# A change to a kernel

A Trainium2 kernel in Tile. Each change is traced through the code before it is run; then its result is given, and at the end why.

## The inputs

From the reference program:

~~~python
D_MODEL = 1024
BATCH = 1
SEQ = 256
DEPTH = 2
GRID_W = 64
CTX_LEN = 256
MIX_WIDTH = D_MODEL
FNET_WIDTH = MIX_WIDTH // 2
FNET_GROUPS = 4
FNET_GROUP_DIM = FNET_WIDTH // FNET_GROUPS
GLA_WIDTH = MIX_WIDTH - FNET_WIDTH
GLA_HEADS = 4
GLA_DV = GLA_WIDTH // GLA_HEADS
GLA_DK = GLA_DV // 2
GLA_QK = GLA_HEADS * GLA_DK
GATE_RANK = 16
GATE_NORMALIZER = 16.0
GLA_CHUNK = 64
D_FF = 2816
N_EXPERTS = 8
TOP_K = 2
EXPERT_FF = 3584
N_DENSE = (DEPTH + 1) // 2
N_MOE = DEPTH // 2
EPS = 1e-6
SPLIT_POINTS = (FNET_WIDTH,
                FNET_WIDTH + GLA_QK,
                FNET_WIDTH + 2 * GLA_QK,
                FNET_WIDTH + 2 * GLA_QK + GLA_WIDTH,
                FNET_WIDTH + 2 * GLA_QK + 2 * GLA_WIDTH,
                FNET_WIDTH + 2 * GLA_QK + 2 * GLA_WIDTH + GATE_RANK)
IN_WIDTH = FNET_WIDTH + 2 * GLA_QK + 2 * GLA_WIDTH + 2 * GATE_RANK
kernel_name = 'hybrid_fnet_gla_moe_dit'
_drawn_inputs = setup_inputs
def setup_inputs(seed: int = 0) -> dict:
    key = jax.random.key(seed)
    ks = jax.random.split(key, 26)
    nrm = lambda k, shape, s: jax.random.normal(k, shape, jnp.float32) * s
    D = D_MODEL
    return {
        'x': nrm(ks[0], (BATCH, SEQ, D), 1.0),
        'c': nrm(ks[1], (BATCH, D), 1.0),
        'ctx': nrm(ks[2], (BATCH, CTX_LEN, D), 1.0),
        'c_ctx': nrm(ks[3], (D,), 1.0),
        'w_mod': nrm(ks[4], (DEPTH, D, 6 * D), 0.5 * D ** -0.5),
        'b_mod': nrm(ks[5], (DEPTH, 6 * D), 0.02),
        'norm_mix_w': 1.0 + nrm(ks[6], (DEPTH, D), 0.02),
        'norm_ffn_w': 1.0 + nrm(ks[7], (DEPTH, D), 0.02),
        'w_in': nrm(ks[8], (DEPTH, D, IN_WIDTH), D ** -0.5),
        'w_gate_f': nrm(ks[9], (DEPTH, GATE_RANK, GLA_QK), GATE_RANK ** -0.5),
        'b_gate_f': nrm(ks[10], (DEPTH, GLA_QK), 0.5),
        'w_gate_b': nrm(ks[11], (DEPTH, GATE_RANK, GLA_QK), GATE_RANK ** -0.5),
        'b_gate_b': nrm(ks[12], (DEPTH, GLA_QK), 0.5),
        'gla_norm_w': 1.0 + nrm(ks[13], (DEPTH, GLA_DV), 0.02),
        'w_out': nrm(ks[14], (DEPTH, MIX_WIDTH, D), MIX_WIDTH ** -0.5),
        'ffn_w1': nrm(ks[15], (N_DENSE, D, D_FF), D ** -0.5),
        'ffn_w3': nrm(ks[16], (N_DENSE, D, D_FF), D ** -0.5),
        'ffn_w2': nrm(ks[17], (N_DENSE, D_FF, D), D_FF ** -0.5),
        'router_w': nrm(ks[18], (N_MOE, D, N_EXPERTS), D ** -0.5),
        'moe_w1': nrm(ks[19], (N_MOE, N_EXPERTS, D, EXPERT_FF), D ** -0.5),
        'moe_w3': nrm(ks[20], (N_MOE, N_EXPERTS, D, EXPERT_FF), D ** -0.5),
        'moe_w2': nrm(ks[21], (N_MOE, N_EXPERTS, EXPERT_FF, D), EXPERT_FF ** -0.5),
        'final_norm_w': 1.0 + nrm(ks[22], (D,), 0.02),
    }
def setup_inputs(seed=0):
    import zlib
    import numpy as np
    out = dict(_drawn_inputs(seed))
    spreads = {}
    factors = {'norm_mix_w': 4.62, 'norm_ffn_w': 3.311, 'gla_norm_w': 8.0, 'final_norm_w': 2.83}
    for name, (base, spread) in spreads.items():
        noise = np.random.default_rng([zlib.crc32(name.encode()), seed]).standard_normal(out[name].shape)
        drawn = base * np.exp(spread * noise) if base else spread * noise
        out[name] = __import__('jax').numpy.asarray(drawn.astype(out[name].dtype))
    for name, factor in factors.items():
        out[name] = (out[name] * factor).astype(out[name].dtype)
    return out
~~~

## The kernel

This version passes the check below. Parts that the changes do not touch are left out, as marked.

~~~python
import math
from contextlib import ExitStack
import numpy as np
import concourse.bass as bass
import concourse.tile as tile
from concourse import mybir
from concourse._compat import with_exitstack
F32 = mybir.dt.float32
F32R = mybir.dt.float32r
BF = mybir.dt.bfloat16
I32 = mybir.dt.int32
U32 = mybir.dt.uint32
AF = mybir.ActivationFunctionType
OP = mybir.AluOpType
PSUM = bass.MemoryType.PSUM
D = 1024
L = 256
KB = 8
DFF = 2816
NFB = DFF // 128
NE = 8
EFF = 3584
EPS = 1e-6
LEVELS = [1, 2, 4, 8, 16, 32, 64]
NRM, NHM, NLM, AHI, ALO = 11, 3, 2, 2, 1
LATER = 250
MA = 2
NHB = 4
TURNS = (128, 64, 128, 64, 128, 64, 128, 64)
# ... lines 30 to 35 stand in the diff
    ident = np.eye(128)
    tri1 = i[:, None] <= i[None, :]
    sq = np.stack([ident, np.ones((128, 128)), tri1], 1)
    masks = []
    for h in LEVELS:
        m = ((i[:, None] // (2 * h)) == (i[None, :] // (2 * h))) & ((i[:, None] // h) != (i[None, :] // h))
        masks.append(m)
    masks = np.stack(masks, 1).astype(np.int32)
    l = np.arange(L)
    ang = 2 * np.pi * ((l[:, None] * l[None, :]) % L) / L
    dl = np.concatenate([np.cos(ang), np.sin(ang)], 1).reshape(2, 128, 512).transpose(1, 0, 2)
    ang = 2 * np.pi * ((i[:, None] * i[None, :]) % 128) / 128
    s = 1.0 / math.sqrt(L * 128)
    dd = np.stack([np.cos(ang) * s, -np.sin(ang) * s], 1)
    f = np.float32
    i8 = np.arange(8)
    rt = np.concatenate([(i8[None, :] < i8[:, None]).reshape(-1), np.arange(1, 129), RANKS, TURNS, i8, 1024 * (i8 == 0)])
    return {
        "k_rt": np.ascontiguousarray(rt[None, :], f),
        "k_sq": np.ascontiguousarray(sq, f),
        "k_masks": np.ascontiguousarray(masks),
        "k_dl": np.ascontiguousarray(dl, f),
        "k_dd": np.ascontiguousarray(dd, f),
    }
@with_exitstack
def hybrid_kernel(ctx: ExitStack, tc: tile.TileContext, a: dict, out: bass.AP, dbg=None, upto="end"):
    nc = tc.nc
    dbg = dbg or {}
    def dump(name, src):
        if name in dbg:
            nc.sync.dma_start(dbg[name], src)
    consts = ctx.enter_context(tc.tile_pool(name="consts", bufs=1))
    modp = ctx.enter_context(tc.tile_pool(name="mods", bufs=1))
    ringp = ctx.enter_context(tc.tile_pool(name="rings", bufs=1, reuse_waits="tile"))
    turn = {"mraw": 0, "blk": 0}
    def ring(kind, i, dt):
        return ringp.tile([128, 4, 512], dt, name=f"{kind}{i}", tag=f"{kind}{i}")
    spots = [ring("rr", i, F32) for i in range(4)]
    def spot(i, n=1):
        return spots[i // 4][:, i % 4:i % 4 + n, :].rearrange("p a b -> p (a b)")
    def blk(dt=F32R):
        k = turn["blk"]
        turn["blk"] += 1
        if k % 2 == 0:
            turn["pair"] = ring("rb", k // 2 % 4, dt)
        assert turn["pair"].dtype == dt
        return turn["pair"][:, k % 2 * 2:k % 2 * 2 + 2]
    wp = ExitStack()
    cA = wp.enter_context(tc.tile_pool(name="constsA", bufs=1, reuse_waits="tile"))
# ... lines 85 to 87 left out
    def place_of(x, n, keep=False):
        if x in places:
            make, again = places[x].pop(0)
            if again and not keep:
                places[x].append((make, again - 1))
# ... lines 93 to 111 left out
    def split_unit(u, place=None):
        raw, shape = u
        with tc.high_priority():
            hi, lo = place or (place_of("hi", raw.shape[1]), place_of("lo", raw.shape[1]))
            ins = nc.scalar.activation(hi, raw, AF.Copy).ins
            behind(ins, W.pop("after", None))
            if place is None:
                W["last"] = ins
            nc.vector.tensor_tensor(lo, raw, hi.bitcast(F32), op=OP.subtract)
        return [x.rearrange("p (a b) -> p a b", a=shape[0]) for x in (hi, lo)]
    def wsrc(w2d, r0, nb, c0, cols):
        return w2d[r0:r0 + nb * 128, c0:c0 + cols].rearrange("(k p) c -> p k c", p=128)
    def mm3(ps, lh, ll, rh, rl, start, stop):
        nc.tensor.matmul(ps, lh, rh, start=start, stop=False)
        nc.tensor.matmul(ps, lh, rl, start=False, stop=False)
        nc.tensor.matmul(ps, ll, rh, start=False, stop=stop)
    tables = {"now": None, "load": None, "users": []}
    def behind(ins, other):
        if other is not None:
            tc.add_manual_dep(ins, other.name, mybir.DependencyInfo(mybir.DependencyClass.NoSync,
                                                                    mybir.DependencyReason.DATA))
    class InOrder:
        def __init__(self, engine):
            self.engine, self.last = engine, None
        def __getattr__(self, name):
            def call(*args, **kw):
                r = getattr(self.engine, name)(*args, **kw)
                behind(r.ins, self.last)
                self.last = r.ins
                return r
            return call
    dv, av = InOrder(nc.vector), InOrder(nc.scalar)
    def table_for(func):
        want = "silu_and_others" if func == AF.Silu else "natural_log_exp_and_others"
        if tables["load"] is None or tables["now"] != want:
# ... lines 147 to 150 left out
    def table_act(dst, src, func, **kw):
# ... lines 152 to 154 left out
        tables["users"].append(ins)
    def table_av(dst, src, func):
        table_for(func)
        ins = av.activation(dst, src, func).ins
        behind(ins, tables["load"])
        tables["users"].append(ins)
    cols = consts.tile([128, 56], F32, name="cols")
    nc.scalar.dma_start(cols, a["k_cols"])
# ... lines 163 to 168 left out
    ident, ones, tri1 = (sqc[:, j, :] for j in range(3))
# ... lines 170 to 178 left out
    pcol = cols[:, 16:50]
# ... lines 180 to 185 left out
        return ps0.tile([128, 512], F32, name="sc", tag="sc", bufs=4)
# ... lines 187 to 192 left out
    for s in range(2):
        xs = mx0.tile([128, 2, D], F32, name="xs", tag=("ul", "gs")[s])
        for t in range(2):
            xin.append(xs[:, t, :])
    def rstd_of(ss, pool, first=None):
        y = pool.tile([128, 1], F32, name="rsy", tag="rsy", bufs=4)
        v = pool.tile([128, 1], F32, name="rsv", tag="rsv", bufs=4)
        bias = epsc if first is None else first
# ... lines 201 to 207 left out
    def rstd_newton(ss, first, pool, i):
        v, w, y, t = (pool.tile([128, 1], F32, name=f"rn{j}", tag=f"rn{j}{i}") for j in range(4))
        nc.vector.scalar_tensor_tensor(v, ss, 1.0 / D, first, op0=OP.mult, op1=OP.add)
# ... lines 211 to 220 left out
    def norm_tile(xt, pool, bufs=2, junk=None):
        ss = cA.tile([128, 1], F32, name="ss", tag="ss", bufs=4)
        xn = xt if junk is not None else pool.tile([128, D], F32, name="xn", tag="xn", bufs=bufs)
        nc.scalar.activation(xn if junk is None else junk, xt, AF.Square, accum_out=ss)
# ... lines 225 to 227 left out
    def h_steps(xns, blks, acol, bcol, pool, tr, h32tag, off=0, mix=(0, 1)):
        for k2 in range(4):
            ps = tr([128, 512]).rearrange("p (j t) -> p j t", j=2)
            for j in range(2):
                kb = 2 * k2 + j
                for t in range(2):
                    nc.tensor.transpose(ps[:, j, t * 128:(t + 1) * 128],
                                        xns[t][:, kb * 128:(kb + 1) * 128], ident)
            for j in range(2):
# ... lines 237 to 245 left out
                else:
                    nc.scalar.activation(h32, ps[:, j, :], AF.Identity, scale=ak, bias=bk)
                    nc.scalar.activation(hi, h32, AF.Copy)
                W["dve"] = nc.vector.tensor_tensor(lo, h32, hi.bitcast(F32), op=OP.subtract).ins
            yield
    with tc.high_priority():
        table_act(cs, cols[:, 0:16], AF.Silu)
        nc.vector.tensor_copy(cst[:, :, 0:2], cs.rearrange("p (x k) -> p k x", x=2))
    nc.vector.tensor_copy(sel, ident.rearrange("p (c q) -> p c q", c=4)[:, :, 0:2])
# ... lines 255 to 264 left out
    for kb in range(KB):
# ... lines 266 to 276 left out
        if 0 < kb < 7:
            nc.tensor.matmul(idle, ident, raw[:, 0:512], start=True, stop=True)
    with tc.high_priority():
        nc.scalar.activation(rows[:, 0:256], mps[:, 0:256], AF.Copy)
# ... lines 281 to 301 left out
    def x_steps():
# ... lines 303 to 308 left out
        yield from h_first[1]
# ... lines 310 to 321 left out
    def mod_chunk(l, col, n_src, rows_out=None, cols_out=None):
        accs = []
        for x in range(n_src):
# ... lines 325 to 327 left out
            accs.append(acc)
# ... lines 329 to 338 left out
        for x in range(n_src):
            ps = small([128, 512])
            if rows_out is not None:
                nc.tensor.matmul(ps, ones, accs[x], start=True, stop=True)
                nc.scalar.activation(rows_out[x], ps, AF.Copy)
# ... lines 344 to 349 left out
    def g_mod(l, which, n_src):
        col = (2 if which == 1 else 5) * D
        if (l, which) == (1, 2):
            for hh in range(2):
                yield from mod_chunk(l, col + hh * 512, n_src, cols_out=[gcol[:, hh * 4:(hh + 1) * 4]])
# ... lines 355 to 357 left out
        for hh in range(2):
            yield from mod_chunk(l, col + hh * 512, n_src,
                                 rows_out=[g[:, hh * 512:(hh + 1) * 512] for g in gp[l, which]])
    def s_mod(l, which, n_src):
        mc = modp.tile([128, 2, 16], F32, name="modc", tag="modc", bufs=2)
        modc[l, which] = mc
        for ch in range(4):
            yield from mod_chunk(l, (0 if which == 0 else 3) * D + ch * 512, n_src,
                                 cols_out=[mc[:, x, ch * 4:(ch + 1) * 4] for x in range(n_src)])
    def pull(gen, n):
        for _ in range(n):
            if next(gen, StopIteration) is StopIteration:
# ... lines 370 to 373 left out
    def gate_weights(l, his, los):
        turn["mraw"] = 2
        raw = load_unit(wsrc(a["w_in"][l], 0, 8, L0, 32), (8, 32), ring="mraw")[0].rearrange("p (k d c) -> p k d c", k=8, d=2)
        for i in range(2):
# ... lines 378 to 380 left out
            flat = gin[i].rearrange("p k g c -> p (k g c)")
            with tc.high_priority():
                nc.scalar.activation(his[i], flat, AF.Copy)
                nc.vector.tensor_tensor(los[i], flat, his[i].bitcast(F32), op=OP.subtract)
        return [[x.rearrange("p (k c) -> p k c", k=4) for x in part] for part in (his, los)]
    def mixer(l, hb, mx, mxe, psp, cat, wl, h_next, mods):
        first = l == 0
        seqs = (0, 1) if first else (1,)
        coff = 0 if first else 256
# ... lines 390 to 393 left out
        def block(name, n, dt, tag=None):
            if first or n > 2:
# ... lines 396 to 405 left out
        def feat(c0, ncol, s0, sink):
            n = 512 - s0 * 256
            nb = ncol // 128
            ps = [psp.tile([128, 512], F32, name="mm", tag="mm", bufs=4) for _ in range(nb)]
            for qd in range(2):
                hi, lo = split_unit(load_unit(wsrc(w, qd * 512, 4, c0, ncol), (4, ncol)))
                for c in range(nb):
# ... lines 413 to 419 left out
        def gates_keys(seqs=(0, 1)):
# ... lines 421 to 423 left out
            if first:
                pull(h_next, 1)
            for s in range(2):
# ... lines 427 to 435 left out
                nc.scalar.activation(lfl[:, ts], ps[0][:, ts], AF.Identity, bias=cols[:, 50:51])
                for c in range(2):
                    for i in (0, nch[s] - 1):
                        nc.scalar.activation(ch[s][:, i, c * 256:(c + 1) * 256], ps[1 + c][:, ts], AF.Copy)
        def tok(c0, tiles, sink):
# ... lines 441 to 443 left out
            for qd in range(4):
                hi, lo = split_unit(load_unit(wsrc(w, qd * 256, 2, c0, 512), (2, 512)))
# ... lines 446 to 456 left out
            return psp.tile([128, 512], F32, name="sc", tag="sc", bufs=4)
# ... lines 458 to 474 left out
        def pick(s, rows, i, o, n, h, step):
            base = ch[s][rows, i, o:o + 1]
            return bass.AP(tensor=base.tensor, offset=base.offset,
                           ap=[list(base.ap[0]), [2 * h, n // (2 * h)], [step * 512 + h, 2], [1, h]])
# ... lines 479 to 485 left out
        def gla():
# ... lines 487 to 507 left out
            for s in seqs:
# ... lines 509 to 513 left out
                for r in range(2):
                    nc.scalar.activation(A[s][r], P[r], AF.Copy, scale=2.0)
            yield
            for lv, h in enumerate(LEVELS):
                for s in range(2):
                    if s in seqs:
                        km = kms.pop() if kms else mx.tile([128, 512], F32, name="km", tag="km", bufs=2)
                        nc.scalar.activation(km, pick(s, slice(0, 128), 0, 0, 512, h, 3), AF.Copy)
# ... lines 522 to 528 left out
            def between(s):
# ... lines 530 to 532 left out
                for r in range(2):
                    nc.scalar.activation(X[s][r], P[r], AF.Copy)
            if first:
# ... lines 536 to 539 left out
            for dr in range(2):
                tp = bank()
                for c in range(2):
                    for t in range(2):
                        o = (c * 2 + t) * 128
                        nc.tensor.transpose(tp[:, o:o + 128], ch[0][:, dr * (nch[0] - 1), c * 256 + t * 128:c * 256 + (t + 1) * 128],
                                            ident)
                nc.scalar.activation(kt[dr].rearrange("p c t x -> p (c t x)"), tp, AF.Copy)
# ... lines 548 to 563 left out
            for s in seqs:
# ... lines 565 to 589 left out
                for r in range(2):
                    sqs.append(temp())
                    nc.scalar.activation(sqs[r], os_[r], AF.Square)
                yield
                for r in range(2):
                    rs = temp()
                    rss.append(rs)
# ... lines 597 to 602 left out
                for r in range(2):
# ... lines 604 to 608 left out
                    for j in range(2):
# ... lines 610 to 613 left out
                        nc.scalar.activation(hi, yj, AF.Copy)
                        nc.vector.tensor_tensor(lo, yj, hi.bitcast(F32), op=OP.subtract)
                yield
        def fourier():
            pend = None
            def along_group(s, g, vh, vl):
# ... lines 620 to 626 left out
                nc.scalar.activation(hi, p2, AF.Copy)
                nc.vector.tensor_tensor(lo, p2, hi.bitcast(F32), op=OP.subtract)
            for s in seqs:
                for g in range(4):
# ... lines 631 to 637 left out
                    nc.scalar.activation(vh, ps, AF.Copy)
# ... lines 639 to 645 left out
        s0 = 0 if first else 1
        def sink_q(c, ps):
            for s in seqs:
                nc.scalar.activation(q[s][:, c, :], ps[:, (s - sb) * 256:(s - sb + 1) * 256], AF.Copy, scale=0.125)
        def sink_v(t, ps):
            nc.scalar.activation(v[t // 2][:, t % 2, :], ps, AF.Copy)
        def sink_u(t, ps):
            t -= 2 * sb
            nc.scalar.activation(uh[:, t, :], ps, AF.Copy)
            nc.vector.tensor_tensor(ul[:, t, :], ps, uh[:, t, :].bitcast(F32), op=OP.subtract)
        def sink_g(c0):
            def f(c, ps):
                nc.scalar.activation(gs[:, :, c0 + c, :], ps.rearrange("p (s t) -> p s t", t=256), AF.Copy)
            return f
        G = gla()
        tl = (0, 1, 2, 3) if first else (2, 3)
        for i, _ in enumerate(gates_keys()):
            if i > (-1 if first else 1):
# ... lines 664 to 667 left out
        qgate.append(1)
# ... lines 669 to 671 left out
        vgate.append(1)
        for c0 in range(2):
            for _ in feat(G0 + c0 * 256, 256, s0, sink_g(2 * c0)):
                pull(G, 1)
                pull(mods, 1)
        gate.append(1)
# ... lines 678 to 690 left out
    def w_out(l, cat, seqs, psp, resid, gx, tmp, coff, half, step=None, last=None):
# ... lines 692 to 699 left out
        def add(ps, s, t, hh):
# ... lines 701 to 704 left out
            half(t, hh)
        for s in seqs:
            tiles = (2 * s, 2 * s + 1)
            for hh in range(2):
                pss = {t: psp.tile([128, 512], F32, name="mm", tag="mm", bufs=4) for t in tiles}
                if hh and last:
                    us = []
                    for qd in range(4):
                        us.append(unit(hh, qd, last["place"]() if qd == 3 else None))
                        if step:
                            step()
                        products(pss[tiles[0]], us[qd], tiles[0], qd)
                    add(pss[tiles[0]], s, tiles[0], hh)
                    for qd in range(4):
                        products(pss[tiles[1]], us[qd], tiles[1], qd)
                        if qd in last:
                            last[qd]()
                    add(pss[tiles[1]], s, tiles[1], hh)
                    continue
                for qd in range(4):
                    if step:
                        step()
                    u = unit(hh, qd)
                    if last:
                        last["split"](qd)
# ... lines 730 to 741 left out
    def constants():
# ... lines 743 to 746 left out
        behind(nc.scalar.activation(dl_h, dlr, AF.Copy).ins, W["act"])
        nc.vector.tensor_tensor(dl_l, dlr, dl_h.bitcast(F32), op=OP.subtract)
        nc.scalar.activation(dd_h, ddr, AF.Copy)
        nc.vector.tensor_tensor(dd_l, ddr, dd_h.bitcast(F32), op=OP.subtract)
    def mods0():
        yield from constants()
        yield from g_mod(0, 1, 2)
        yield from s_mod(0, 1, 2)
# ... lines 755 to 768 left out
        some = [hbp.tile([128, 2, 512], F32R, name="hbk") for _ in range(4)]
# ... lines 770 to 774 left out
    ff = tc.alloc_tile_pool(name="ff", bufs=1, side="right", reuse_waits="tile")
# ... lines 776 to 780 left out
    class Norms:
        def __init__(self, l, which, mc, pool, junk, tr=None, blks=None, off=(0, 256)):
            self.cols = lambda s: acols(l, which, mc, 1 - s)
            self.pool, self.junk, self.tr, self.blks, self.off = pool, junk, tr, blks, off
            self.ss, self.ys, self.gens = {}, {}, []
        def half(self, t, hh):
# ... lines 787 to 797 left out
        def start(self, s, pool=None, xns=None, **h32tag):
# ... lines 799 to 801 left out
            self.gens.append(h_steps(xns, self.blks, *self.cols(s), pool or self.pool, lambda sh: self.tr(sh),
                                     h32tag or {"tag": "h32", "bufs": 3}, off=self.off[s], mix=(0, 0, 1)))
        def step(self):
# ... lines 805 to 813 left out
    w_out(0, cat0, (0, 1), ps0, resid, gp[0, 1],
          lambda: ff.tile([128, 512], F32, name="tm", tag="tm", bufs=2), 0, n2.half, n2.step)
# ... lines 816 to 829 left out
    def mods1():
        yield from g_mod(0, 2, 2)
        yield from s_mod(1, 0, 2)
        yield from g_mod(1, 1, 1)
        yield from s_mod(1, 1, 1)
        yield from g_mod(1, 2, 1)
# ... lines 836 to 838 left out
    before = rt[:, 0:64].rearrange("p (e f) -> p e f", e=8)
    iota = rt[:, 64:192]
    ranks, rooms, names, ahead0 = (rt[:, 192 + 8 * i:200 + 8 * i] for i in range(4))
    rw = hbp.tile([128, KB, NE], F32, name="rw", bufs=1)
    nc.gpsimd.dma_start(rw, a["router_w"][0].rearrange("(k p) e -> p k e", p=128))
    rwa = hbp.tile([128, KB, NE], F32, name="rwa", bufs=1)
    lgb = hbp.tile([128, NE], F32, name="lgb", bufs=1)
    lg = hbp.tile([128, 2, NE], F32, name="lg", bufs=1)
# ... lines 847 to 858 left out
    def gated(p1, p3):
        sil = ff.tile([128, 512], F32, name="sil", tag="sil", bufs=2)
        table_act(sil, p1, AF.Silu)
        nc.vector.tensor_mul(sil, sil, p3)
        hb_ = blk()
        nc.scalar.activation(hb_[:, 0, :], sil, AF.Copy)
        nc.vector.tensor_tensor(hb_[:, 1, :], sil, hb_[:, 0, :].bitcast(F32), op=OP.subtract)
        return hb_
    groups = [(0, 8), (8, 8), (16, 6)]
    for gi, (f0, nf) in enumerate(groups):
        hT = []
        first = []
        if gi == 0:
            first = [(up_weights(f, n), up_bank()) for f, n in ((0, "ffn_w1"), (0, "ffn_w3"), (1, "ffn_w1"))]
            for w, p in first:
                up(p, w, CTX)
            while n2.step():
                pass
        for f in range(f0, f0 + nf):
            pp = []
            for n in ("ffn_w1", "ffn_w3"):
                if first:
                    w, p = first.pop(0)
# ... lines 882 to 885 left out
                pp.append(p)
            hT.append(gated(*pp))
            pull(m1, 2)
        last = gi == 2
        if last:
# ... lines 891 to 897 left out
            nc.vector.tensor_mul(rwa, rw, AXM[0][:, :, None].to_broadcast([128, KB, NE]))
            nc.vector.tensor_mul(rw, rw, AXM[1][:, :, None].to_broadcast([128, KB, NE]))
            nc.vector.tensor_reduce(lgb, rw.rearrange("p k e -> p e k"), axis=mybir.AxisListType.X, op=OP.add)
            lgbp = small(None)[:, :NE]
            nc.tensor.matmul(lgbp, ones, lgb, start=True, stop=True)
            nc.vector.tensor_copy(lgb, lgbp)
        for tiles in (((0, 1), (2, 3)) if last else ((0, 1, 2, 3),)):
            for hh in range(2):
                cc = slice(hh * 512, (hh + 1) * 512)
                pss = {t: psF.tile([128, 512], F32, name="y", tag="y", bufs=4) for t in tiles}
                for j0 in range(0, nf, 2):
                    if n1:
                        n1.step()
                    hi, lo = split_unit(load_unit(wsrc(a["ffn_w2"][0], (f0 + j0) * 128, 2, hh * 512, 512), (2, 512)))
                    for t in tiles:
                        ts = slice(t * 128, (t + 1) * 128)
                        for j in range(2):
                            mm3(pss[t], hT[j0 + j][:, 0, ts], hT[j0 + j][:, 1, ts], hi[:, j, :], lo[:, j, :],
                                j0 + j == 0, j0 + j == nf - 1)
                        if j0 + 2 == nf:
# ... lines 918 to 920 left out
                            if last:
                                n1.half(t, hh)
# ... lines 923 to 928 left out
    assert not n1.step()
# ... lines 930 to 939 left out
    ps1 = tc.alloc_tile_pool(name="ps1", bufs=1, space=PSUM, reuse_waits="tile")
    def small(shape):
        return ps1.tile([128, 512], F32, name="sc", tag="sc", bufs=4)
    cats1 = {}
    def cat1(kb):
        if kb not in cats1:
            pair = hbp.tile([128, 2, 2, 256], F32R, name="hbk")
            k0 = kb - kb % 2
            cats1.update({k0: pair[:, 0], k0 + 1: pair[:, 1]})
# ... lines 949 to 957 left out
    def logits(t, hh):
        if hh == 0:
            lgp[t] = small(None)[:, :NE]
        ps = small(None)
        for j in range(4):
            c0 = hh * 512 + j * 128
            nc.tensor.transpose(ps[:, j * 128:(j + 1) * 128], resid[t][:, c0:c0 + 128], ident)
        xT = mx1e()
        nc.scalar.activation(xT, ps, AF.Copy)
# ... lines 967 to 998 left out
    def gather_first(t):
        if t == 0:
            g0.extend(ps1.tile([128, 512], F32, name="g0", tag="mm", bufs=4) for _ in range(2))
# ... lines 1002 to 1005 left out
    def router_half(t, hh):
        nM.half(t, hh)
        routing.append(logits(t, hh))
# ... lines 1009 to 1016 left out
    def moe_up(wn, i, c0, cols, k0, nk):
        return load_unit(wsrc(expert(wn, i), k0 * 128, nk, c0, cols), (nk, cols))
# ... lines 1019 to 1023 left out
    held = dict(places)
    places.clear()
    def split_ahead(qd):
        i, part = qd // 2, slice(qd % 2 * 1024, (qd % 2 + 1) * 1024)
        W["after"] = W["last"]
# ... lines 1029 to 1068 left out
    mo = tc.alloc_tile_pool(name="moe", bufs=1, side="right", reuse_waits="tile")
    mb = tc.alloc_tile_pool(name="moeb", bufs=1, side="right", reuse_waits="tile")
# ... lines 1071 to 1075 left out
    HG = {0: tokens(0)}
# ... lines 1077 to 1087 left out
    hgh, hgl = HG[0]
    h32 = [mb.tile([128, 4, 128], F32, name="h32", tag="ys", bufs=2) for _ in range(2)]
    for turn_ in range(2):
        for eng in range(2):
            for j in range(4):
# ... lines 1093 to 1097 left out
                else:
                    W["after"] = av.activation(hgh[:, kb, :], pj, AF.Identity, scale=ak, bias=bk).ins
# ... lines 1100 to 1102 left out
    dv.tensor_mul(comb, comb, selm)
    dv.tensor_reduce(den, comb, axis=mybir.AxisListType.X, op=OP.add)
    dv.reciprocal(den, den)
    dv.tensor_mul(comb, comb, den[:, :, None].to_broadcast([128, 2, 8]))
    ps1.release()
    psM = ctx.enter_context(tc.tile_pool(name="psM", bufs=1, space=PSUM, reuse_waits="tile"))
    cntp = psM.tile([128, 512], F32, name="cntp", tag="sc", bufs=6 - NHB)[:, :16].rearrange("p (t e) -> p t e", t=2)
    ybank = psM.tile([128, 512], F32, name="y", tag="y", bufs=2)
    whole = modp.tile([128, 10], I32, name="whole")
    def scps():
        return psM.tile([128, 512], F32, name="sc", tag="sc", bufs=6 - NHB)
    acc = []
    turns = modp.tile([128, 6, 8], F32, name="turns")
    def plan():
        nc.tensor.matmul(cntp, ones, selm, start=True, stop=True)
        yield
        sc = [mo.tile([128, 6, 8, 8], F32, name="plan", tag="sil", bufs=2) for _ in range(2)]
        by, c1, c2 = sc[0], sc[1][:, 0], sc[1][:, 1]
        key, rk = sc[1][:, 2, 0], sc[1][:, 2, 1]
        src = sc[1][:, 3].rearrange("p a b -> p (a b)")[:, 0:48].rearrange("p (r e) -> p r e", r=6)
        dv.tensor_copy(src[:, 5], cntp[:, 0, :])
        dv.tensor_add(src[:, 5], src[:, 5], cntp[:, 1, :])
        dv.tensor_copy(src[:, 0:2], pm)
        dv.tensor_copy(src[:, 2:4], comb)
        dv.tensor_copy(src[:, 4], names)
        dv.tensor_add(key, src[:, 5], ahead0)
        yield
        ke, kf = key[:, :, None].to_broadcast([128, 8, 8]), key[:, None, :].to_broadcast([128, 8, 8])
        dv.tensor_tensor(c1, kf, ke, op=OP.is_gt)
        dv.tensor_tensor(c2, kf, ke, op=OP.is_equal)
        dv.tensor_mul(c2, c2, before)
        dv.tensor_add(c1, c1, c2)
        dv.tensor_reduce(rk, c1, axis=mybir.AxisListType.X, op=OP.add)
        yield
        dv.tensor_tensor(c1, rk[:, None, :].to_broadcast([128, 8, 8]), ranks[:, :, None].to_broadcast([128, 8, 8]),
                         op=OP.is_equal)
        for r in range(6):
            dv.tensor_mul(by[:, r], c1, src[:, r, None, :].to_broadcast([128, 8, 8]))
        dv.tensor_reduce(turns, by, axis=mybir.AxisListType.X, op=OP.add)
        yield
        dv.tensor_copy(whole[:, 0:8], turns[:, 4])
        dv.tensor_tensor(key, turns[:, 5], rooms, op=OP.subtract)
        dv.tensor_reduce(rk[:, 0:1], key, axis=mybir.AxisListType.X, op=OP.max)
        dv.tensor_reduce(rk[:, 1:2], src[:, 5], axis=mybir.AxisListType.X, op=OP.max)
        dv.tensor_scalar(rk[:, 0:1], rk[:, 0:1], 0.0, None, op0=OP.max)
        dv.tensor_copy(whole[:, 8:10], rk[:, 0:2])
    gates = []
    fws = []
    def expert_pass(base, rooms_of, number, PM, CB):
# ... lines 1152 to 1157 stand in the diff
            for t in range(2):
                dv.tensor_scalar(oh[:, t], iota, PM(t, e), nM.ys[2 + t], op0=OP.is_equal, op1=OP.mult)
            yield
            HG[e] = tokens(e)
            for k4 in range(2):
                ps = scps()
                for j in range(4):
                    kb = 4 * k4 + j
                    for t in range(2):
                        nc.tensor.matmul(ps[:, j * 128:(j + 1) * 128], resid[2 + t][:, kb * 128:(kb + 1) * 128],
                                         oh[:, t, :], start=(t == 0), stop=(t == 1))
                yield
                h32 = mb.tile([128, 4, 128], F32, name="h32", tag="ys", bufs=2)
                hgh, hgl = (x[:, 4 * k4:4 * k4 + 4, :] for x in HG[e])
                for j in range(4):
                    kb = 4 * k4 + j
                    av.activation(h32[:, j, :], ps[:, j * 128:(j + 1) * 128], AF.Identity,
                                  scale=AXM[0][:, kb:kb + 1], bias=AXM[1][:, kb:kb + 1])
                av.activation(hgh, h32, AF.Copy)
                yield
                dv.tensor_tensor(hgl, h32, hgh.bitcast(F32), op=OP.subtract)
        def gather_group(es):
            es = sorted(es, key=lambda e: rooms_of[e])
            starts, n = {}, 0
            for e in es:
                starts[e] = n
                n += rooms_of[e]
            i = es[0] // 4
            oh = (rxp, mo)[i].tile([128, 2, n], F32R, name="ohg", tag=f"ohg{i}")
            for e in es:
                cols_ = slice(starts[e], starts[e] + rooms_of[e])
                OH[e] = oh[:, :, cols_].bitcast(F32)
                for t in range(2):
                    dv.tensor_scalar(oh[:, t, cols_], iota[:, 0:rooms_of[e]], PM(t, e), None, op0=OP.is_equal)
            yield
            ns = sum(short(e) for e in es)
            hs = mb.tile([128, KB, ns, 64], F32, name="hgs", tag=f"hgs{i}")
            longs = [e for e in es if not short(e)]
            for k, e in enumerate(es[:ns]):
                HG[e] = hs[:, :, k, :]
            for e in longs:
                hg = mb.tile([128, 2, KB, 128], F32R, name="hg", tag=f"hg{e // 2 % 2}")
                HG[e] = hg[:, 0], hg[:, 1]
            for k2 in range(4):
                fc = slice(k2 * 256, (k2 + 1) * 256)
                xh, xl = (mb.tile([128, 2, 256], F32R, name=x, tag="ys", bufs=2) for x in ("xh", "xl"))
                for t in range(2):
                    av.activation(xh[:, t], resid[2 + t][:, fc], AF.Copy, scale=nM.ys[2 + t])
                    dv.scalar_tensor_tensor(xl[:, t], resid[2 + t][:, fc], nM.ys[2 + t], xh[:, t].bitcast(F32),
                                            op0=OP.mult, op1=OP.subtract)
                yield
                for j in range(2):
                    kb = 2 * k2 + j
                    jc = slice(j * 128, (j + 1) * 128)
                    ps = scps()
                    for x in (xh, xl):
                        for t in range(2):
                            nc.tensor.matmul(ps[:, :n], x[:, t, jc], oh[:, t, :], start=(x is xh and t == 0),
                                             stop=(x is xl and t == 1))
                    yield
                    ak, bk = AXM[0][:, kb:kb + 1], AXM[1][:, kb:kb + 1]
                    av.activation(hs[:, kb].rearrange("p a b -> p (a b)"), ps[:, :ns * 64], AF.Identity, scale=ak, bias=bk)
                    h32 = mo.tile([128, 2, 128], F32, name="h32", tag="oht")
                    for k, e in enumerate(longs):
                        pe_ = ps[:, starts[e]:starts[e] + 128]
                        av.activation(HG[e][0][:, kb, :], pe_, AF.Identity, scale=ak, bias=bk)
                        dv.tensor_scalar(h32[:, k], pe_, ak, bk, op0=OP.mult, op1=OP.add)
                        dv.tensor_tensor(HG[e][1][:, kb, :], h32[:, k], HG[e][0][:, kb, :].bitcast(F32), op=OP.subtract)
        def add_rows(e, hh, t, ps):
            if not acc:
                acc.append(mb.tile([128, 2, D], F32, name="macc", tag="macc"))
            to = acc[0][:, t, hh * 512:(hh + 1) * 512]
            if e == 0 and base == 0:
# ... lines 1231 to 1233 left out
            if e == NE - 1:
                squared(t, hh)
        def finish(e, y):
            oh = OH[e]
            gated = base > 0 or e == NE - 1
            ps = scps()
            for t in range(2):
                tc_ = slice(t * 128, (t + 1) * 128)
                if short(e):
                    for o in (0, 64):
                        nc.tensor.matmul(ps[o:o + 64, tc_], oh[:, t, :], ident, start=True, stop=True)
                else:
                    nc.tensor.transpose(ps[:, tc_], oh[:, t, :], ident)
            def high(hh):
                yh, yl = (mb.tile([128, 512], F32R, name=n, tag="ys", bufs=2) for n in ("yh", "yl"))
                av.activation(yh, y[hh], AF.Copy)
                return yh, yl
            if not gated and not short(e):
                yh, yl = high(0)
                yield
            oht = mo.tile([128, 256], F32 if gated or short(e) else F32R, name="oht", tag="oht")
            dv.tensor_scalar(oht, ps[:, 0:256], 0.0, None, op0=OP.is_gt)
            o = [oht[:, t * 128:(t + 1) * 128] for t in range(2)]
            if short(e):
                ys = mb.tile([128, 512], F32, name="yg", tag="ys", bufs=2)
                for hh in range(2):
# ... lines 1260 to 1262 left out
                    elif hh == 0:
                        av.activation(ys, y[0], AF.Copy)
                yield
                for t in range(2):
                    ps = [scps() for _ in range(2)]
# ... lines 1268 to 1275 left out
            if gated:
                yield
                for hh in range(2):
                    yh = mb.tile([128, 512], F32, name="yg", tag="ys", bufs=2)
                    dv.tensor_mul(yh, y[hh], gates[0][:, hh * 512:(hh + 1) * 512])
                    yield
                    ps = [scps() for _ in range(2)]
                    for t in range(2):
                        nc.tensor.matmul(ps[t], o[t], yh, start=True, stop=True)
                    for t in range(2):
                        add_rows(e, hh, t, ps[t])
                    yield
                return
            for hh in range(2):
                dv.tensor_tensor(yl, y[hh], yh.bitcast(F32), op=OP.subtract)
                if hh == 0:
                    yield
                else:
                    for t in range(2):
                        yield
                        add_rows(e, 0, t, ps[t])
                    yield
                ps = [scps() for _ in range(2)]
                for t in range(2):
                    nc.tensor.matmul(ps[t], o[t], yh, start=True, stop=False)
                    nc.tensor.matmul(ps[t], o[t], yl, start=False, stop=True)
                if hh == 0:
                    yh, yl = high(1)
                yield
            for t in range(2):
                add_rows(e, 1, t, ps[t])
                yield
        def gate_rows():
            if gates:
                return
            gates.append(place_of("raw", D, keep=True))
            for hh in range(2):
                dg = mb.tile([128, 4, 128], F32, name="dg", tag="ys", bufs=2)
                for j in range(4):
                    k = 4 * hh + j
                    dv.tensor_scalar(dg[:, j, :], ident, gcol[:, k:k + 1], None, op0=OP.mult)
                yield
                ps = scps()
                nc.tensor.matmul(ps, ones, dg.rearrange("p a b -> p (a b)"), start=True, stop=True)
                yield
                av.activation(gates[0][:, hh * 512:(hh + 1) * 512], ps, AF.Copy)
                yield
        def residual():
            for t in range(2):
                for cc in (slice(0, 512), slice(512, 1024)):
                    dv.tensor_mul(acc[0][:, t, cc], acc[0][:, t, cc], gates[0][:, cc])
                    yield
                    dv.tensor_add(acc[0][:, t, cc], acc[0][:, t, cc], resid[2 + t][:, cc])
                    yield
# ... lines 1330 to 1366 stand in the diff
            for b in range(cols // 512):
                ps = scps()
                for f in range(4):
                    i = 4 * b + f
                    o = i // step * (cols // 2) + i % step
                    nc.tensor.transpose(ps[:, f * 128:(f + 1) * 128], flat[:, o:o + 127 * step + 1:step], ident)
                yield
                ps4 = ps.rearrange("p (f s) -> p f s", f=4)
                hi, lo = (ht[:, x, 4 * b:4 * b + 4] for x in range(2))
                av.activation(hi, ps4, AF.Copy)
# ... lines 1377 to 1393 stand in the diff
                    bc = slice(b * 512, (b + 1) * 512)
                    for j in range(nk):
                        kb = k0 + j
                        nc.tensor.matmul(H[i][b], hgh[:, kb, :], hi[:, j, bc], start=(kb == 0), stop=False)
                        nc.tensor.matmul(H[i][b], hgh[:, kb, :], lo[:, j, bc], start=False, stop=False)
                    for j in range(nk):
                        kb = k0 + j
                        nc.tensor.matmul(H[i][b], hgl[:, kb, :], hi[:, j, bc], start=False, stop=(kb == 7))
# ... lines 1402 to 1410 stand in the diff
                ht = HT[e, c]
                for j in range(nj):
                    on, off = first and j == 0, last and j == nj - 1
                    for hh in range(2):
                        xc = slice(hh * 512, (hh + 1) * 512)
                        if short(e):
                            nc.tensor.matmul(Y[e][0][hh * 64:hh * 64 + 64], ht[:, j0 + j, half], hi[:, j, xc],
                                             start=on, stop=off)
                        else:
                            f = half * step + j0 + j
                            mm3(Y[e][hh], ht[:, 0, f, :], ht[:, 1, f, :], hi[:, j, xc], lo[:, j, xc], on, off)
                return then
            def load():
                r0 = c0 + half * (cols // 2)
                rows = expert("moe_w2", number(e))[r0:r0 + cols // 2].rearrange("(p s) d -> p s d", s=step)
# ... lines 1426 to 1453 stand in the diff
            for _ in gather(0):
                pass
        todo, his, ahead, todo_done = steps(), [], [], []
        def fill():
            while len(his) + len(ahead) < AHI:
                load, products, whole_ = next(todo, (None, None, None))
                if load is None:
                    if not todo_done:
                        todo_done.append(1)
                        fws.append(place_of("raw", D))
                        src = bass.AP(tensor=a["final_norm_w"].tensor, offset=a["final_norm_w"].offset,
                                      ap=[[0, 128], [1, D]])
                        behind(nc.sync.dma_start(fws[-1], src).ins, W["load"])
                    break
                u = units.pop(0) if units else load()
                if isinstance(u, tuple):
                    raw, shape = u
                    hi = None
                    if not whole_:
                        hi = place_of("hi", raw.shape[1])
                        with tc.high_priority():
                            behind(av.activation(hi, raw, AF.Copy).ins, W.pop("after", None))
                    u = raw, shape, hi
                his.append((u, products))
            while his and len(ahead) < ALO:
                u, products = his.pop(0)
                if isinstance(u, tuple):
                    raw, shape, hi = u
                    parts = [raw, raw]
                    if hi is not None:
                        lo = place_of("lo", raw.shape[1])
                        with tc.high_priority():
                            dv.tensor_tensor(lo, raw, hi.bitcast(F32), op=OP.subtract)
                        parts = [hi, lo]
                    u = [x.rearrange("p (a b) -> p a b", a=shape[0]) for x in parts]
                ahead.append((u, products))
        fill()
        while ahead:
            (hi, lo), products = ahead.pop(0)
            then = products(hi, lo)
            fill()
            while behind_work and not pull(behind_work[0], 1):
                behind_work.pop(0)
            if then:
                then()
            for g in chunks:
                next(g, None)
    ssf = modp.tile([128, 2, 2], F32, name="ssf")
# ... lines 1502 to 1511 left out
    def output():
        gens = [rstd_newton(ssf[:, t, 1:2], ssf[:, t, 0:1], modp, t) for t in range(2)]
        yf = list(zip(*gens))[-1]
        for hh in range(2):
            cc = slice(hh * 512, (hh + 1) * 512)
            for t in range(2):
# ... lines 1518 to 1520 left out
                else:
                    nc.scalar.activation(res[t][:, cc], res[t][:, cc], AF.Copy, scale=yf[t])
# ... lines 1523 to 1525 left out
    def number(e):
        if e not in kept:
            kept[e] = nc.values_load(whole[0:1, e:e + 1], engines=[SP], min_val=0, max_val=NE - 1,
                                     skip_runtime_bounds_check_because="a sum of 0 to 7, each once, times a one-hot row")
        return kept[e]
    def by_turn(t, e):
# ... lines 1532 to 1534 left out
    expert_pass(0, TURNS, number, by_turn,
                lambda t, e: comb[:, t, 0:1] if e == 0 else turns[:, 2 + t, e:e + 1])
    output()
    if upto != "nofb":
        for column, room, base in ((8, 0, 0), (9, 128, 128)):
            over = nc.values_load(whole[0:1, column:column + 1], min_val=0, max_val=256)
            with tc.If(over > room):
                tables.update(load=None, users=[])
                expert_pass(base, (128,) * NE, lambda e: e, by_number, lambda t, e: comb[:, t, e:e + 1])
# ... lines 1544 to 1546 left out
    mo.release()
# ... lines 1548 to 1551 left out
def kernel(**inputs):
    import concourse.bacc as bacc
    from concourse.bass_utils import run_bass_kernel_spmd
# ... lines 1555 to 1557 left out
    cols = np.concatenate([np.reshape(inputs[n], (-1, 128)) for n in
                           ("c", "c_ctx", "norm_mix_w", "norm_ffn_w", "gla_norm_w")] + [np.zeros((6, 128), np.float32)])
    cols[50, 16::32] = 1
    arrays["k_cols"] = np.ascontiguousarray(cols.T)
    gw = np.zeros((4, 32, 2, 128), np.float32)
    for g in range(4):
        d, half = "fb"[g // 2], slice(g % 2 * 128, g % 2 * 128 + 128)
        gw[g, :16] = np.swapaxes(inputs["w_gate_" + d][:, :, half], 0, 1)
        gw[g, 16] = inputs["b_gate_" + d][:, half]
# ... lines 1567 to 1574 left out
~~~

## The check

Each version is built for the chip and then run in the instruction-level simulator with its race detector on. The run must end, and the outputs must be finite and agree with the reference within bounds. A version can fail by a data race, a semaphore race, a deadlock, NaN or inf, wrong values, a read of memory that it has not written, or a refusal by the build. The simulator fills memory that was never written with NaN and refuses most reads of bytes that still belong to an earlier tile. Tile gives a tile its slot at its first write; tiles of one tag take their slots in the order in which the code first writes them, while other ready work may be reordered; a deadlock over slots is found when the kernel is built. The race detector takes semaphore waits and drains, with what follows from them, as order. Queue order serves between TensorE's matmuls and transposes, except in the row-tile case below; on another engine it does not order a compute instruction's write after an earlier compute instruction's read, whatever the distance. It also counts as data races, when nothing orders them, two engines on one PSUM bank and 32-partition quadrant, reads included; two matmuls from different row tiles of one tiling mode into one bank and quadrant; and two Pool instructions in which different Q7 cores both read or both write the same 16 partitions, the cores being counted from each operand's start partition. A wait on an engine's compute instruction covers its earlier compute instructions. Most reads of SBUF or PSUM bytes last written under another tensor's name are refused, padding included.

## Change 1, to the kernel above

~~~diff
--- before.py
+++ after.py
@@ -30,6 +30,8 @@
 LONG, SHORT = iter((0, 1, 2, 3)), iter((4, 5, 6, 7))
 RANKS = [next(LONG) if n == 128 else next(SHORT) for n in TURNS]
 CHUNKS = [(0, 1024), (1024, 1024), (2048, 1024), (3072, 512)]
+WIDE = [(0, 2048), (2048, 1536)]
+WIDE_END = [(0, 2048), (2048, 1024), (3072, 512)]
 U0, Q0, K0, V0, G0, L0 = 0, 512, 768, 1024, 1536, 2048
 def host_consts():
     i = np.arange(128)
@@ -1152,6 +1154,8 @@
         OH = {0: oh0}
         behind_work = []
         short = lambda e: rooms_of[e] == 64
+        def chunks_of(e):
+            return CHUNKS if not short(e) else WIDE_END if e == NE - 1 else WIDE
         def gather(e):
             OH[e] = (mo if e % 2 else rxp).tile([128, 2, 128], F32, name="oh", tag=f"ohg{1 if e % 2 else 0}")
             oh = OH[e]
@@ -1330,37 +1334,39 @@
         H, Y, HT, chunks = {}, {}, {}, []
         if base or PM is not by_turn:
             dv.last = av.last = None
+        def part_of(e, c, b):
+            return min(512, chunks_of(e)[c][1] // (2 if short(e) else 1) - 512 * b)
         def gate(e, c):
             HT[e, c] = sil = mo.tile([128, 2, 512], F32, name="sil", tag="sil", bufs=2)
-            n = min(512, CHUNKS[c][1] // (2 if short(e) else 1))
             for b, h in enumerate(H[0]):
+                n = part_of(e, c, b)
                 table_av(sil[:, b, :n], h[:, :n], AF.Silu)
         def chunk(e, c):
-            sil, cols = HT[e, c], CHUNKS[c][1]
+            sil, cols = HT[e, c], chunks_of(e)[c][1]
             step = cols // 256
-            n = min(512, cols // (2 if short(e) else 1))
             for b, h in enumerate(H[1]):
+                n = part_of(e, c, b)
                 dv.tensor_mul(sil[:, b, :n], sil[:, b, :n], h[:, :n])
-            if c == 2 and e == NE - 1 and base == 0:
-                behind_work.append(residual())
             if c == 2 and e + 1 < NE and PM is not by_turn:
                 behind_work.append(gather(e + 1))
             if e == NE - 1 and c == 1 and base == 0:
-                behind_work.append(gate_rows())
+                behind_work.extend([gate_rows(), residual()])
             if e == 0 and c == 0 and PM is by_turn:
                 behind_work.append(plan())
-            if PM is by_turn and (e, c) in ((0, 1), (3, 1)):
+            if PM is by_turn and (e, c) in ((0, 1), (3, 0)):
                 behind_work.append(gather_group(range(1, 4) if e == 0 else range(4, 8)))
             yield
             flat = sil.rearrange("p b c -> p (b c)")
             if short(e):
                 yield
-                ps = scps()
-                for j in range(step):
-                    nc.tensor.transpose(ps[:, j * 128:(j + 1) * 128], flat[:, j:cols // 2:step], ident)
-                yield
-                ht = mo.tile([128, 4, 2, 64], F32, name="hts", tag="ht", bufs=2)
-                av.activation(ht[:, :step].rearrange("p j h s -> p (j h s)"), ps[:, :step * 128], AF.Copy)
+                ht = mo.tile([128, 8, 2, 64], F32, name="hts", tag="ht", bufs=2)
+                for j0 in range(0, step, 4):
+                    ps = scps()
+                    n = min(4, step - j0)
+                    for j in range(n):
+                        nc.tensor.transpose(ps[:, j * 128:(j + 1) * 128], flat[:, j0 + j:cols // 2:step], ident)
+                    yield
+                    av.activation(ht[:, j0:j0 + n].rearrange("p j h s -> p (j h s)"), ps[:, :n * 128], AF.Copy)
                 HT[e, c] = ht
                 return
             ht = mo.tile([128, 2, 8, 128], F32R, name="ht", tag="ht", bufs=2)
@@ -1377,17 +1383,19 @@
                 dv.tensor_tensor(lo, ps4, hi.bitcast(F32), op=OP.subtract)
             HT[e, c] = ht
         def up(e, c, i, k0, nk, then):
-            c0, cols = CHUNKS[c]
+            c0, cols = chunks_of(e)[c]
             def products(hi, lo):
-                nb = 1 if short(e) else cols // 512
+                nb = -(-cols // (1024 if short(e) else 512))
                 if k0 == 0:
                     H[i] = [psM.tile([128, 512], F32, name="h", tag="h", bufs=NHB) for _ in range(nb)]
                 if short(e):
-                    n = cols // 2
                     for j in range(nk):
-                        for x in range(2):
-                            nc.tensor.matmul(H[i][0][x * 64:x * 64 + 64, :n], HG[e][:, k0 + j, :],
-                                             hi[:, j, x * n:(x + 1) * n], start=(k0 + j == 0), stop=(k0 + j == 7))
+                        for b in range(nb):
+                            n = part_of(e, c, b)
+                            for x in range(2):
+                                o = x * cols // 2 + 512 * b
+                                nc.tensor.matmul(H[i][b][x * 64:x * 64 + 64, :n], HG[e][:, k0 + j, :], hi[:, j, o:o + n],
+                                                 start=(k0 + j == 0), stop=(k0 + j == 7))
                     return then
                 hgh, hgl = HG[e]
                 for b in range(nb):
@@ -1402,9 +1410,9 @@
                 return then
             return (lambda: moe_up(("moe_w1", "moe_w3")[i], number(e), c0, cols, k0, nk)), products, short(e)
         def down(e, c, half, j0, nj, then):
-            c0, cols = CHUNKS[c]
+            c0, cols = chunks_of(e)[c]
             step = cols // 256
-            first, last = c == 0 and half == 0 and j0 == 0, c == len(CHUNKS) - 1 and half == 1 and j0 + nj == step
+            first, last = c == 0 and half == 0 and j0 == 0, c == len(chunks_of(e)) - 1 and half == 1 and j0 + nj == step
             def products(hi, lo):
                 if first:
                     Y[e] = [psM.tile([128, 512], F32, name="y", tag="y", bufs=2) for _ in range(1 if short(e) else 2)]
@@ -1426,28 +1434,28 @@
                 return load_unit(rows[:, j0:j0 + nj], (nj, D))
             return load, products, short(e)
         def downs(e, c, nj, then):
-            step = CHUNKS[c][1] // 256
+            step = chunks_of(e)[c][1] // 256
             for half in range(2):
                 for j0 in range(0, step, nj):
                     yield down(e, c, half, j0, nj, then if half and j0 + nj == step else None)
         def steps():
-            end = len(CHUNKS) - 1
+            end = [len(chunks_of(e)) - 1 for e in range(NE)]
             for e in range(NE):
-                for c, (c0, cols) in enumerate(CHUNKS):
-                    small_ = e == NE - 1 and c == end
+                for c, (c0, cols) in enumerate(chunks_of(e)):
+                    small_ = e == NE - 1 and c == end[e]
                     nk = (1024 if small_ else 2048) // cols
                     for i in range(2):
                         for k0 in range(0, KB, nk):
                             then = (lambda e=e, c=c: chunks.append(chunk(e, c))) if i else lambda e=e, c=c: gate(e, c)
                             yield up(e, c, i, k0, nk, then if k0 + nk == KB else None)
                     if e or c:
-                        prev = (e, c - 1) if c else (e - 1, end)
+                        prev = (e, c - 1) if c else (e - 1, end[e - 1])
                         yield from downs(*prev, 1 if small_ else 2, None if c else
                                          lambda p=e - 1: behind_work.append(finish(p, Y[p])))
             def finished():
                 for _ in finish(NE - 1, Y[NE - 1]):
                     pass
-            yield from downs(NE - 1, end, 1, finished)
+            yield from downs(NE - 1, end[NE - 1], 1, finished)
         if base:
             dv.tensor_scalar(pm, pm, -float(base), None, op0=OP.add)
         if PM is not by_turn:
~~~

### Trace

1. Diff, in order.
 - New constants `WIDE`, `WIDE_END`, and `chunks_of(e)`: long experts keep `CHUNKS`; short ones take two chunks, and expert 7 takes three.
 - `part_of`, `gate`, `chunk`: per-bank widths into `sil` (tag `sil`) from PSUM tag `h`.
 - `residual()` is queued with `gate_rows()` at (7,1); `gather_group(4..7)` is queued at (3,0).
 - Short transposes run in groups of up to 4 through tag `sc`; `hts` grows to 8 steps under tag `ht`.
 - `up`: `nb` banks per short half, new slices of `hi`.
 - `down`, `downs`, `steps`: `chunks_of` and a per-expert `end`.

2. Coverage. `TURNS` makes 1, 3, 5, 7 short. 2048+1536 = 3584 and 2048+1024+512 = 3584, both equal to `EFF`. The passes with `(128,) * NE` have no short expert, so `CHUNKS` serves them with `end` 3.

3. `up` for a short expert.
 - `nk = 2048 // cols`: cols 2048 gives 1, cols 1536 gives 1, cols 1024 gives 2, and the small last chunk gives `1024 // 512` = 2. All divide 8, so `k0 + nk == KB` is reached.
 - Banks: `-(-2048 // 1024)` = 2, 1536 gives 2, 1024 and 512 give 1.
 - Do the column slices cover 1536? `part_of` gives 512, then 768-512 = 256. `o = x * cols // 2 + 512 * b` gives 0, 512, 768, 1280, and 1280+256 = 1536. Exact, with no overlap.
 - Each output is at most 512 fp32, one bank.

4. Accumulation flags. For one bank, x=0 writes partitions 0-63 and x=1 writes 64-127. `start` is true only at k=0. The PSUM page of the Trainium skill says `first_mm` clears the bank on the quadrants written, so the halves do not clear each other, and the two values of `b` are separate banks. Both groups stay intact.

5. PSUM space. H[0] takes two `h` tiles and H[1] two; `bufs=NHB` is 4, as for a long 1024-column chunk. The next H[0] is first written after `gate` has read the old pair in code. With `sc` 2 and `y` 2 the total remains 8 banks.

6. Unwritten `sil` columns. With 1536 columns, bank 1 fills only flat 512..767. Does a transpose read beyond? `flat[:, j0 + j:cols // 2:step]` stops at 768 with step 6: 128 columns, the last below 768. For 2048: stop 1024, step 8, again 128. For 1024: 512 and 4; for 512: 256 and 2. Only written columns are read.

7. The transpose loop. Step 8: j0 = 0 and 4, n = 4 each. Step 6: n = 4, then `min(4, 6 - 4)` = 2, and the copy takes `ps[:, :256]` into `ht[:, 4:6]`. Steps 4 and 2 run once. `HT[e, c] = ht` comes after the last copy. `hts` is 8*2*64*4 = 4096 bytes per partition; the long `ht` of the same tag is 2*8*128*4 = 8192, so the slot does not grow.

8. `down`. For cols 1536, half 1: r0 = 2048+768, 768 rows viewed with s = 6, row p*6+s. The transpose put column p*6+j of half x at `ht[p, j, x]`, so rows and hidden units agree. nj = 2 divides 8 and 6; `last` tests `chunks_of(e)`, so the accumulation ends at c=1 (c=2 for expert 7).

9. Is `HT` turned before `down` uses it? The generator now needs five advances. For expert 3, downs(3,0) comes after 2 downs of expert 2 and 16 ups. The tightest end is expert 7: between chunk (7,2) and its downs stand 8 downs of (7,1). Five fit.

10. Moved `gather_group` at (3,0). Number iterations from the last up of (3,0) as 0.
 - The loop pulls `behind_work` before `then()` and the chunks, so the gather's first pull is at 1. It has 1 + 4*3 = 13 yields and ends at pull 14, iteration 14.
 - HG[4] is first needed after 2 + 16 + 8 = 26 iterations. It is complete in time.
 - `hg1` held expert 2, whose ups are over; `ohg1` and `hgs1` belong to this group, while expert 3 reads `ohg0` and `hgs0`.

11. `finish(2)` is now behind that gather, where it formerly came first. Does Y[3] take a `y` slot before Y[2] is read?
 - `finish(2)` is appended at 2 and starts at 14. Pulls: `high(0)` at 14, `yl` at 15, `high(1)` at 16, the last subtraction from `y[1]` at 17.
 - downs(3,0) begin at 2+16+1 = 19, with Y[3]'s first write. The reads precede it by two iterations.

12. `sc` (two slots) in the same stretch.
 - Chunk (3,0): A at 2; gather P0 at 3, then copy of A, then B. At 4, P0 is read before P1 is written, then B is copied. Never more than two live.
 - Chunk (3,1) begins at 18: its A is transposed at 20. `finish(2)` writes Q0, Q1 at pull 7, also 20, just before. Three are live, so A waits for `add_rows` on Q0.
 - Is there a cycle? Q0 is read at pull 8, iteration 21, before the chunk's `av.activation` on A in that iteration. Nothing emitted on `dv` or `av` before that read depends on A. Likewise Q1 is read at 22 before B is copied. A is delayed only; the chain is acyclic.

13. Other meetings.
 - Experts 1 and 5: `finish` starts at 3 with tile T; A is copied before B is written, T is read at 4, and the pair is first written at 5, after B is done.
 - Experts 2, 4, 6: six downs of the short predecessor, so `finish` starts at 7 and the next chunk starts at 14; the gap of 7 equals the old 3 to 10. Part of short `finish` is left out, but its spacing to that chunk is unchanged.

14. Expert 7. `finish(6)` runs 3 to 12; (7,1) queues `gate_rows`, `residual` at 10; `gate_rows` runs 12 to 17, `residual` 18 to 26. The first-in order puts `residual` after `finish(6)` and after both gate halves. `finish(7)` runs at 38, adding rows already multiplied by `gates[0]`. The sum is right. In the base-0 overflow pass `gate_rows` returns at once if gates exist, and the order is the same.

15. Loads. Units of (1,2048) and (1,1536) go through `load_unit`, whose body is left out, and `place_of`, whose return lines are left out; 1536 is a new size, below the 2048 already used. Whether a place accepts it, and whether `again` counts bear 46 rather than 42 units per short expert, is not printed. Short units skip `hi`/`lo` places, so no such size arises there.

16. Weighing. No fault is found in indices, flags, slots or order. The riskiest access is the late `finish(2)` against Y[3] and `sc`; it is closed by `dv.tensor_tensor(yl, y[hh], ...)` at 17 ahead of the write at 19, and by `add_rows` preceding the copy of A. The unseen place maker for 1536 columns is the remaining doubt. The forecast is a pass; a deadlock over slots would be the next candidate.

Verdict before the run: it passes the check (chance of passing: 80 in 100).

### Result

The version passed the check. It also gave the right result on a Trainium2 chip.

## Why change 1 passed

A near version deadlocked:

~~~text
DeadlockException: Deadlock detected!
Tile yh_7760 (needed by I-7762, InstActivation from kernel.py::140) is waiting for a slot of tag 'ys' of pool 'moeb' (bufs=2); all of that tag's slots are held by yh_7730, yl_7731.
Tile sc_7755 (needed by I-7758, InstMatmult from kernel.py::1304) is waiting for a slot of tag 'sc' (without tag= or offset=, a tile's tag is its name) of pool 'psM' (bufs=2); all of that tag's slots are held by sc_7743, sc_7754.
Tile rr0_7998 (needed by I-7999, InstDMACopy from kernel.py::104) is waiting for a slot of tag 'rr0' (without tag= or offset=, a tile's tag is its name) of pool 'rings' (bufs=1); all of that tag's slots are held by rr0_7866.
[cut]
~~~

From that version to this one:

~~~diff
--- before.py
+++ after.py
@@ -1362,6 +1362,4 @@
                 ht = mo.tile([128, 8, 2, 64], F32, name="hts", tag="ht", bufs=2)
                 for j0 in range(0, step, 4):
-                    if j0:
-                        yield
                     ps = scps()
                     n = min(4, step - j0)
~~~

The tight place is the overlap of a long expert's `finish` with the next short expert's first chunk, both using tag `sc` with two slots. Counting from the last up of that chunk, group A is transposed at 2, copied at 3, and group B is transposed at 3 and copied at 4. `finish` starts at 3 with `high(0)` and writes its pair at 5, directly before `yh, yl = high(1)`. B is already copied.

The near version's `if j0:` / `yield` moves B to 4 and its copy to 5, after that iteration's `finish` pull. The message fits, with roles likely:
- `sc_7743` is B, and `sc_7754`, `sc_7755` are the pair.
- `sc_7755` waits for B's copy.
- That copy stands behind I-7762 on `av`, which `InOrder` chains through `behind(r.ins, self.last)`.
- I-7762 needs `yh_7760`, whose `ys` slots `yh_7730` and `yl_7731` are held until the matmuls into `sc_7755` finish.

The cycle closes; the `rr0_7998` wait is likely a consequence. Here the copy of A and B's transposes share one advance, so B's copy comes one advance earlier. The deciding rule, from the code and the message, is that a tile's slot cannot come from a reader ordered behind the waiter. In the passing kernel one `sc` tile per short chunk was copied at 3, ahead of the pair.

The trace in hindsight. The forecast was right. Step 13 decided it: "the pair is first written at 5, after B is done". It names experts 1 and 5 only; expert 7, meeting `finish(6)` from 3, has the same spacing. One count is false: step 15's 46 rather than 42 units per short expert holds for experts 1, 3 and 5, while expert 7 has 52 before and after the change. Step 16 ranked the late `finish(2)` against `Y[3]` and `sc` as riskiest, whereas the near run broke at the pair against B.

Step 12 rested partly on the left-out body of `add_rows`, step 13 on the partly left-out short `finish`, and step 15 on the unseen place maker. The pass settles for this version that 1536-column loads and 46 units for each of experts 1, 3 and 5 are accepted.

To carry over. When a change splits a generator's work over more tiles of a two-slot tag, count the advances between each tile's write and its copy, and check that no other generator's pull between them puts on the same ordered engine an instruction that needs that slot first.
